# A change to a kernel

A Trainium2 kernel in raw Bass. Each change is traced through the code before it is run; then its result is given, and at the end why.

## The inputs

From the reference program:

~~~python
D_MODEL = 1024
BATCH = 1
SEQ = 256
DEPTH = 2
CHUNK = 64
N_MEM = 256
NORM_EPS = 1e-6
NEG_BIG = -1e30
GATE_CLIP = 60.0
MIX_WIDTH = D_MODEL
POOL_WIDTH = MIX_WIDTH // 2
POOL_WINDOWS = (2, 4, 8, 16)
POOL_GROUPS = len(POOL_WINDOWS)
POOL_GROUP_DIM = POOL_WIDTH // POOL_GROUPS
REC_WIDTH = MIX_WIDTH - POOL_WIDTH
REC_EXPAND = 128
REC_HEADS = REC_WIDTH // REC_EXPAND
REC_HEAD_DIM = REC_WIDTH // REC_HEADS
ATT_HEADS = 16
ATT_HEAD_DIM = MIX_WIDTH // ATT_HEADS
BAND_CHUNKS = 8
BAND = (BAND_CHUNKS + 1) * CHUNK
REL_CLIP = 256
MEM_HEADS = 4
MEM_HEAD_DIM = D_MODEL // MEM_HEADS
FF_DIM = 4 * D_MODEL
N_EVEN = (DEPTH + 1) // 2
N_ODD = DEPTH // 2
N_A_LAYERS = DEPTH // 2
N_B_LAYERS = DEPTH - N_A_LAYERS
HEAD_DIM = 64
SB_HEADS = D_MODEL // HEAD_DIM
SWA_Q_HEADS = D_MODEL // HEAD_DIM
SWA_KV_HEADS = 4
SWA_GROUP = SWA_Q_HEADS // SWA_KV_HEADS
WINDOW = 128
Q_BLOCK = 128
D_FF = 2816
ROPE_THETA = 10000.0
RMS_EPS = 1e-6
FFN_RES_SCALE = 0.5
def setup_inputs(seed=0):
    out = dict(first_inputs(seed))
    for name, value in second_inputs(seed + 1).items():
        if name != "x":
            out[name + "_2"] = value
    return out
def setup_inputs(seed=0):
    import zlib
    import numpy as np
    out = dict(_drawn_inputs(seed))
    spreads = {}
    factors = {'rec_out_gain': 2.774,
     'rel_bias': 4.163,
     'ffn1_norm_2': 8.0,
     'mix_norm_2': 8.0,
     'ffn2_norm_2': 8.0,
     'kv_norm_2': 8.0,
     'swa_sinks_2': 200.0,
     'final_norm_2': 23.749}
    for name, (base, spread) in spreads.items():
        noise = np.random.default_rng([zlib.crc32(name.encode()), seed]).standard_normal(out[name].shape)
        drawn = base * np.exp(spread * noise) if base else spread * noise
        out[name] = __import__('jax').numpy.asarray(drawn.astype(out[name].dtype))
    for name, factor in factors.items():
        out[name] = (out[name] * factor).astype(out[name].dtype)
    return out
~~~

## The kernel

This version passes the check below. Parts that the changes do not touch are left out, as marked.

~~~python
from contextlib import ExitStack
import numpy as np
import concourse.bass as bass
from concourse import mybir
P = 128
S = 256
TB = S // P
D = 1024
KT = D // P
CH = 256
RAW = 3
RING = 3
# ... lines 13 to 15 left out
LOWEST = -3e38
REL = 256
# ... lines 18 to 24 left out
PAIRS = 8
HALVED = 2
PARTS = ("v0", "v1", "q0", "k0", "q1", "k1", "q2", "k2", "q3", "k3", "v2", "v3")
SCORES_BEHIND = {4: 0, 5: 1, 6: 2, 7: 3, 8: 4, 9: 5, 10: 6, 11: 7}
TURNS_BEHIND = {5: 0, 6: 1, 7: 2, 8: 3, 9: 4, 10: 5, 11: 6, 12: 7}
# ... lines 30 to 33 left out
        self.chunk, self.copied, self.added = chunk, copied, added
        self.hid, self.hid_hi, self.up, self.head, self.ctx, self.rot, self.front, self.summed = hid, hid_hi, up, head, ctx, rot, front, summed
def constants():
# ... lines 37 to 63 left out
    swa = []
    for b in range(TB):
        qq = q[b][:, None]
        kk = tok[None, :]
        seen = slice(0, (b + 1) * P)
        swa.append(np.where((qq - kk >= 0) & (qq - kk < 128), 0.0, NEG)[:, seen])
    t["swa"] = np.concatenate(swa, 1)
    t["strict"] = (i[:, None] < i[None, :])
    half = 32
    freq = np.float32(10000.0) ** (-np.arange(half, dtype=np.float32) / np.float32(half))
    ang = tok.astype(np.float32)[None, :] * freq[:, None].astype(np.float32)
    t["cos"] = np.tile(np.cos(ang), (4, 1))
    t["sin"] = np.tile(np.sin(ang), (4, 1))
    turn = np.zeros((P, P))
    for d in range(P):
        if d % 64 < half:
            turn[d + half, d] = -1.0
# ... lines 81 to 88 stand in the diff
def build(nc, a, out):
    f32 = mybir.dt.float32
# ... lines 91 to 99 left out
    def sem(name):
        return ctx.enter_context(nc.semaphore(name))
    with ctx:
# ... lines 103 to 113 left out
        ident = sb("ident", [P, P])
        zeros = sb("zeros", [P, 512], bf16)
# ... lines 116 to 120 left out
        Y = ctx.enter_context(nc.psum_tensor("Y", [P, 4, 512], f32))
        C = ctx.enter_context(nc.psum_tensor("C", [P, 4, 512], f32))
        used = [0]
        def room(cols, start=None):
            at = used[0] if start is None else start
            used[0] = at + cols
            assert used[0] <= 15872
            return arena[:, at:at + cols]
        def tiles(ap, n):
            return ap.rearrange("p (a b) -> p a b", a=n)
# ... lines 131 to 146 left out
        pool_w = tiles(room(4 * P), 4)
# ... lines 148 to 154 left out
        first_row, first_ones = scores[0:1, 0:D], scores[0:1, D:D + P]
        room(0, 0)
# ... lines 157 to 164 stand in the diff
        pr = [pr_all[:, i * 2 * S:(i + 1) * 2 * S] for i in range(3)]
        pT = [pT_all[:, i * 2 * S:(i + 1) * 2 * S] for i in range(3)]
        mask = room(SEEN)
        a_stat = tiles(room(5 * 32), 5)
        sinks = room(32)
# ... lines 170 to 176 stand in the diff
        rounded = mem_hl.rearrange("p a b c -> p (a b c)")
        keep_h, keep_l = ([tiles(rounded[:, (2 * k + i) * 2 * SEEN:(2 * k + i + 1) * 2 * SEEN], 2) for i in range(2)] for k in range(2))
        suffix_r, minus_r = (rounded[:, 8 * SEEN + k * P:8 * SEEN + (k + 1) * P] for k in range(2))
# ... lines 180 to 186 stand in the diff
        loaded = [sem(f"loaded{i}") for i in range(RAW)]
        hi_split = sem("hi_split")
# ... lines 189 to 197 left out
        x_ready = sem("x_ready")
# ... lines 199 to 218 left out
        stick_in, swa_in = sem("stick_in"), sem("swa_in")
# ... lines 220 to 235 left out
        scores_scaled = sem("scores_scaled")
        scores_max = sem("scores_max")
        probs_ready = sem("probs_ready")
        probs_scaled = sem("probs_scaled")
        probs_turned = sem("probs_turned")
        probs_copied = sem("probs_copied")
        probs_used = sem("probs_used")
# ... lines 243 to 249 stand in the diff
        fold_exp = sem("fold_exp")
        soft_ready = sem("soft_ready")
# ... lines 252 to 256 left out
        def weight(name, l):
            return a[name] if l is None else a[name][l]
        def col(name, l, c, off=0):
            first = c * CH + off
            return weight(name, l).rearrange("(k p) n -> p k n", p=P)[:, :, bass.ds(first, CH)]
        def wide_col(name, l, c):
            part, first = c % 2 * 512, c // 2 * 512
            return weight(name, l)[part:part + 512, first:first + 512].rearrange("(k p) n -> p k n", p=P)
        def source(spec):
            name, l, c, kind, _ = spec
            return wide_col(name, l, c) if kind == "W" else col(name, l, c)
        def row(name, l, r, off=0):
# ... lines 269 to 298 left out
        net = [("norm", "at"), ("even_cols", even_cols, even_to), ("even",), ("rows", "w_out_ab", 0),
# ... lines 300 to 318 left out
        N_REL, N_GLU = FF // CH, DFF // CH
# ... lines 320 to 346 left out
        before, so_far = [], dict(norm=0, rms=0, xn=0, turned=0, x=0, y=0, chunk=0, copied=0, hid=0,
                                  hid_hi=0, up=0, head=0, ctx=0, rot=0, front=0, summed=0, added=0)
# ... lines 349 to 353 left out
        att_added = [at.added for s, at in before if s[0] == "att"]
# ... lines 355 to 357 left out
        for s, at in before:
            if s[0] in ("post", "meanwhile"):
                gain_done.append((x_ready, at.x + TB))
            if s[0] in ("norm", "even_cols", "meanwhile"):
                gain_done.append((xn_ready, 2 * (at.xn + TB)))
        def behind_post(at):
# ... lines 364 to 369 stand in the diff
            return C[:, h % 4, :]
        def halves_of(pair):
# ... lines 372 to 391 left out
        def qkv_half(j, i, kind):
            to, parts, size = qkv_to[j][:, i, :], [Y[:, i, k * S:(k + 1) * S] for k in range(2)], 64 ** -0.5 if PARTS[j][0] == "q" else 1.0
# ... lines 394 to 405 left out
        def _(sp):
# ... lines 407 to 418 left out
            for s, at in before:
# ... lines 420 to 441 left out
                elif s[0] == "relu_ff":
                    l, end = s[1], n + 2 * N_REL - 1
# ... lines 444 to 450 left out
                elif s[0] == "swiglu":
                    wi, wo, l, end = s[1] + "_w_in_2", s[1] + "_w_out_2", s[2], n + 3 * N_GLU - 1
# ... lines 453 to 461 left out
                elif s == ("norm", "out"):
                    for b in range(TB):
                        for i in range(2):
                            sp.wait_ge(xn_ready, 2 * (at.xn + b) + i + 1)
                            part = slice(i * 512, (i + 1) * 512)
# ... lines 467 to 469 left out
        def _(pool):
            for i, factor in enumerate((1, 4, -4)):
                nc.gpsimd.memset(eps[:, i:i + 1], factor * EPS)
# ... lines 473 to 482 stand in the diff
            for s, at in before:
# ... lines 484 to 500 left out
                        pool.dma_start(to, src).then_inc(even_in, 16)
# ... lines 502 to 513 stand in the diff
                        nc.gpsimd.memset(tiles(bias[i], 2)[64:P, :, 192:S], NEG).then_inc(bias_masked, 1)
                    table = a["rel_reversed"]
                    def load_bias(p):
                        if p >= 2:
                            pool.wait_ge(scores_scaled, at.head + 2 * p - 2)
                        to = tiles(bias[p % 2], 2)
                        first = 2 * p * (2 * REL + 1) + REL - S + 1
                        for q, keys in ((0, S), (64, 192)):
                            src = bass.AP(table.tensor, first + q, [[1, 64], [2 * REL + 1, 2], [1, keys]])
                            pool.dma_start(to[q:q + 64, :, 0:keys], src).then_inc(bias_in[p % 2], 16)
                    load_bias(0)
                    load_bias(1)
# ... lines 526 to 532 stand in the diff
                        pool.dma_start(to, src).then_inc(stick_in, 16)
                    pool.wait_ge(stick_in, 48)
                    nc.gpsimd.tensor_scalar(unseen_b[:], mask[:, 0:P], -1.0, -NEG, ALU.add, ALU.mult).then_inc(unseen_ready, 1)
                    nc.gpsimd.tensor_copy(ident_b[:], ident[:]).then_inc(unseen_ready, 1)
        @block.scalar
        def _(act):
            seq = [0]
            def again(ins):
                seq[0] += 1
                ins.then_inc(act_seq, 1)
                act.wait_ge(act_seq, seq[0])
            def exp_and_ln():
                nc.scalar.preload_act_table_set("natural_log_exp_and_others")
            def hi(n, t=None):
# ... lines 547 to 552 left out
                nc.scalar.activation(w_hi[:, n % RING, :], raw[:, n % RAW, :], ACT.Copy).then_inc(hi_split, 1)
            def hi_front(n):
                act.wait_ge(half_in[n], 16)
                nc.scalar.activation(w_hi[:, n, 0:1024], raw[:, n, 0:1024], ACT.Copy).then_inc(half_hi, 1)
            def hi_back(n):
                act.wait_ge(loaded[n], 16)
                nc.scalar.activation(w_hi[:, n, 1024:2048], raw[:, n, 1024:2048], ACT.Copy).then_inc(hi_split, 1)
            def guess(src, b, at, shift=0):
                j = 2 * at.rms + b
                nc.scalar.activation(xn[:, b, :], src, ACT.Square, accum_out=stat[:, 0, j:j + 1]).then_inc(squared, 1)
# ... lines 563 to 566 left out
                nc.scalar.activation(stat[:, 2, j:j + 1], stat[:, 1, j:j + 1], ACT.Exp, scale=-0.5).then_inc(guessed, 1)
            def norm_guess(to, at, behind_rows=False):
                for b in range(TB):
# ... lines 570 to 575 left out
                    else:
                        act.wait_ge(x_ready, at.x - 1 + b)
                    guess(mem_x[:, b, :] if to == "mem" else x[:, b, :], b, at)
            def norm_hi(to, at, banks, blocks=range(TB)):
                for b in blocks:
                    for h in range(2):
                        act.wait_ge(xt_ready, at.turned + 2 * b + h + 1)
                        nc.scalar.activation((mem_h if to == "mem" else at_h)[:, 4 * h:4 * h + 4, b * P:(b + 1) * P],
                                             tiles(banks[:, 2 * b + h, :], 4), ACT.Copy).then_inc(at_hi, 1)
            def x_guess(b, at, shift=0):
                act.wait_ge(x_ready, at.x - 1 + b)
                guess(x[:, b, :], b, at, shift)
            def y_guess(b, at, shift=0):
                if b == 0:
                    act.wait_ge(y_ready, at.y)
# ... lines 591 to 605 stand in the diff
                if late:
                    hi(then.chunk - 2 + AHEAD)
# ... lines 608 to 634 left out
            def copied(i, specs, to, at):
                if specs[i][3] == "W":
                    if to[i] is not None:
                        first = (i - 1) % 4
                        act.wait_ge(chunk_done, at.chunk + i + 1)
                        nc.scalar.activation(to[i], C[:, first:first + 2, :], ACT.Copy).then_inc(cols_copied, 2)
# ... lines 641 to 648 left out
            def part_copied(i, kind, at):
# ... lines 650 to 658 left out
                else:
                    act.wait_ge(chunk_done, at.chunk + i + 1)
                    to, parts, size = qkv_half(i, 1, kind)
                    nc.scalar.activation(to, parts[0], ACT.Copy, scale=size).then_inc(half_copied, 1)
            def first_half_copied(i, kind, at):
                act.wait_ge(half_done, first_halves(at) + i - 1)
                to, parts, size = qkv_half(i, 0, kind)
# ... lines 666 to 757 left out
            def contexts(i, at, kind):
                if kind == "stick":
                    act.wait_ge(weights_used, 2 * i + 2)
                else:
                    act.wait_ge(probs_used, at.head + (i + 1 if kind == "mem" else 2 * i + 2))
                if kind == "mem":
                    nc.scalar.activation(at_h[:, 2 * i:2 * i + 2, :], tiles(ctx_bank(kind, i), 2), ACT.Copy).then_inc(ctx_hi, 1)
                elif kind == "band":
                    nc.scalar.activation(tiles(att_pair(0, i), 2), backwards(att_bank(i)), ACT.Copy).then_inc(ctx_hi, 1)
                else:
                    nc.scalar.activation(att_pair(0, i), att_bank(i), ACT.Copy).then_inc(ctx_hi, 1)
            def mem_att(specs, to, at):
                n, h0 = at.chunk, at.head
                def mem_exps(i):
                    act.wait_ge(scores_max, h0 + i + 1)
                    if i >= 3:
                        act.wait_ge(probs_turned, h0 + i - 2)
                    for b in range(TB):
                        j = 2 * i + b
                        last = nc.scalar.activation(pr[i % 3][:, b * S:(b + 1) * S], mem_bank(i)[:, b * S:(b + 1) * S], ACT.Exp,
                                                    bias=a_stat[:, 0, j:j + 1], scale=0.0625, accum_out=a_stat[:, 1, j:j + 1])
                    last.then_inc(probs_ready, 1)
                def mem_out(k):
                    act.wait_ge(probs_turned, h0 + k + 1)
                    if k >= 2:
                        act.wait_ge(probs_used, h0 + k - 1)
                    nc.scalar.activation(pT[k % 2], turn_bank(k), ACT.Copy).then_inc(probs_copied, 1)
# ... lines 785 to 801 left out
                mem_out(3)
                contexts(2, at, "mem")
# ... lines 804 to 820 stand in the diff
                def query(c):
                    act.wait_ge(chunk_done, n + c + 1)
                    if c < 2:
                        nc.scalar.activation(to[c], key_banks(c)[:, :, 0:S], ACT.Copy).then_inc(half_copied, 1)
                    else:
                        nc.scalar.activation(to[c], tiles(part_bank(c), 2), ACT.Copy).then_inc(cols_copied, 1)
# ... lines 827 to 830 left out
                exps("swa", 0, at)
                hi(n + 4)
                exps("swa", 1, at)
                query(2)
                exps("swa", 2, at)
                hi(n + 5)
                exps("swa", 3, at)
                query(3)
                contexts(0, at, "swa")
                exps("swa", 4, at)
# ... lines 841 to 843 left out
                exps("swa", 5, at)
                contexts(3, at, "swa")
                exps("swa", 6, at)
                exps("swa", 7, at)
# ... lines 848 to 853 left out
            def softplus(p):
                for h in (2 * p, 2 * p + 1):
                    act.wait_ge(folded, h + 1)
                    nc.scalar.activation(band_sc[h % 4], band_sc[h % 4], ACT.Exp, scale=-1.0).then_inc(fold_exp, 1)
# ... lines 858 to 888 left out
                            exps("band", SCORES_BEHIND[j - 1], at)
# ... lines 890 to 895 left out
            def even_cols_(specs, to, at):
                f = f_t.rearrange(flat)
                for i in range(len(specs)):
# ... lines 899 to 923 left out
                    elif i == 8:
# ... lines 925 to 931 left out
                        for g in range(4):
                            last = nc.scalar.activation(hid_pairs[0][:, g, :], Y[:, 2 + g // 2, g % 2 * S:(g % 2 + 1) * S], ACT.Copy,
                                                        scale=pscale[:, g:g + 1])
                        last.then_inc(mix_hi, 1)
            def even(at):
                act.wait_ge(decays_ready, 1)
                nc.scalar.activation(f_h, tiles(f_t.rearrange(flat), 4), ACT.Copy).then_inc(decays_hi, 1)
                for l in range(1 + len(LEVELS)):
# ... lines 940 to 942 left out
                    bank = 2 * (l % 2)
# ... lines 944 to 947 left out
                    nc.scalar.activation(to, sums, ACT.Exp).then_inc(level_exp, 1)
# ... lines 949 to 955 left out
                nc.scalar.activation(h_stat[:, 2, :], h_stat[:, 1, :], ACT.Exp, scale=-0.5).then_inc(rec_guessed, 1)
                hi(at.chunk + 1 + AHEAD)
                for b in range(TB):
                    act.wait_ge(rec_turned, b + 1)
                    nc.scalar.activation(at_h[:, 4:8, b * P:(b + 1) * P], tiles(C[:, b, :], 4), ACT.Copy).then_inc(rec_hi, 1)
            act.wait_ge(setup, 1)
            exp_and_ln()
            for i, (s, at) in enumerate(before):
                behind = net[i - 2 if net[i - 1][0] == "add" else i - 1][0] in ("rows", "att", "swa", "relu_ff", "swiglu")
                if s == ("norm", "same") or s[0] == "post" and net[i + 1] == ("norm", "ahead"):
                    continue
# ... lines 967 to 973 stand in the diff
                    post(at, behind)
# ... lines 975 to 980 left out
                elif s[0] == "rows":
                    rows(at, 2 if s[1] == "w_out_ab" else 0, 2 if net[i + 1][0] == "post" else 3)
# ... lines 983 to 996 left out
        def _(dve):
            V = nc.vector
            seq = [0]
            def again(ins):
                seq[0] += 1
                ins.then_inc(dve_seq, 1)
                dve.wait_ge(dve_seq, seq[0])
            def lo(n, t=None):
                if n >= N_CHUNKS:
                    return
                dve.wait_ge(hi_split, n + 1 if t is None else t * 6 + (n + 1))
# ... lines 1008 to 1100 left out
            def add_ahead(factor, at, then, doubled):
                add(factor, at, [0])
                norm_scale("at", then, [0], 0, 2)
                add(factor, at, [1])
                norm_lo("at", then, C, [0])
                if doubled:
                    lo_part(then.chunk - 1 + AHEAD, 0)
                    norm_scale("at", then, [1], 0, 2)
                    norm_lo("at", then, C, [1])
                    lo_part(then.chunk - 1 + AHEAD, 1).then_inc(lo_split, 1)
                    return
                lo_part(then.chunk - 1 + AHEAD, 0)
                norm_scale("at", then, [1], 0, 2)
                lo_part(then.chunk - 1 + AHEAD, 1).then_inc(lo_split, 1)
                norm_lo("at", then, C, [1])
# ... lines 1116 to 1129 left out
            def add(factor, at, blocks=range(TB)):
# ... lines 1131 to 1140 left out
            def added(i, to, at):
                dve.wait_ge(half_copied, at.added + i + 1)
                V.tensor_tensor(to[i], two_banks(i)[:, :, S:2 * S], to[i], ALU.add).then_inc(cols_added, 1)
            def part_added(i, k, kind, at):
                dve.wait_ge(half_copied, at.added + 2 * (i - 2) + k + 1)
                to, parts, size = qkv_half(i, k, kind)
# ... lines 1147 to 1240 left out
            def mem_att(at):
                n, h0 = at.chunk, at.head
                def mem_max(i):
                    two = slice(2 * i, 2 * i + 2)
                    dve.wait_ge(scores_ready, h0 + i + 1)
                    if i >= 2:
                        dve.wait_ge(probs_ready, h0 + i - 1)
                    V.reduce_max(a_stat[:, 4, two], tiles(mem_bank(i), 2), X).then_inc(scores_scaled, 1)
                    dve.wait_ge(scores_scaled, h0 + i + 1)
                    V.tensor_scalar(a_stat[:, 0, two], a_stat[:, 4, two], -0.0625, None, ALU.mult).then_inc(scores_max, 1)
                def mem_shares(k):
                    two = slice(2 * k, 2 * k + 2)
                    dve.wait_ge(probs_ready, h0 + k + 1)
# ... lines 1254 to 1269 left out
                added(3, q_to, at)
# ... lines 1271 to 1274 left out
                for i in range(4):
                    contexts(i, at, "mem")
# ... lines 1277 to 1283 stand in the diff
                    dve.wait_ge(scores_ready, h0 + h + 1)
                    if h >= 4:
# ... lines 1286 to 1311 stand in the diff
                    dve.wait_ge(probs_turned, at.head + h + 1)
                    if h >= 4:
                        dve.wait_ge(probs_used, at.head + h - 3)
                    V.tensor_copy(head_pT[h % 4], C[:, 2 + h % 2, 0:SEEN]).then_inc(probs_copied, 1)
            def swa(at):
                n, bank = at.chunk, lambda h: C[:, h % 2, :]
                def query_added(c):
                    dve.wait_ge(half_copied, at.added + c + 1)
                    V.tensor_tensor(q_to[c], key_banks(c)[:, :, S:2 * S], q_to[c], ALU.add).then_inc(cols_added, 1)
                lo(n + 2)
                query_added(0)
                rope_(qT, 0, at.rot, 0)
                query_added(1)
                dve.wait_ge(sink_ready, 1)
                maxima("swa", 0, at, bank)
# ... lines 1327 to 1361 stand in the diff
                probs_out(7, at)
                lo(n + 7)
# ... lines 1364 to 1366 left out
            def fold(p):
                for h in (2 * p, 2 * p + 1):
                    dve.wait_ge(z_ready, h + 1)
                    V.tensor_scalar(band_sc[h % 4].bitcast(i32), stick_bank(h)[:, 0:SEEN].bitcast(i32), 0x7FFFFFFF, None,
                                    ALU.bitwise_and).then_inc(folded, 1)
            def keeps(p):
                for h in (2 * p, 2 * p + 1):
                    dve.wait_ge(soft_ready, h + 1)
                    V.scalar_tensor_tensor(pair_pr[p % 3][:, h % 2, :], stick_bank(h)[:, 0:SEEN], 0.0, band_sc[h % 4],
                                           ALU.max, ALU.add).then_inc(keep_ready, 1)
# ... lines 1377 to 1383 left out
            def att(kind, at):
                if kind == "band":
                    dve.wait_ge(bias_masked, 2)
                for j in range(15):
# ... lines 1388 to 1392 left out
                    if p is not None:
                        if kind == "band":
                            maxima("band", p, at, lambda h: C[:, h % 2, :])
                        else:
                            fold(p)
                    if kind == "band" and j - 1 in TURNS_BEHIND:
                        probs_out(TURNS_BEHIND[j - 1], at)
                    for k in CONTEXTS_BEHIND.get(j - 1, ()) if j != 12 else ():
# ... lines 1401 to 1407 stand in the diff
                    if 2 <= j <= 9:
                        part_added(j, 0, kind, at)
                    if j == 11 and kind == "band":
                        contexts(4, at, kind)
                    lo(at.chunk + j + AHEAD)
            def rope_(t, c, done, bank=None):
                turned_to = Y[:, c if bank is None else bank, :]
                cos, sin = (rope[:, i:i + 1, :].broadcast_to([P, 2, S]) for i in range(2))
                dve.wait_ge(turned, done + c + 1)
                if c >= 1:
                    dve.wait_ge(rotated, done + c)
                V.tensor_tensor(tiles(rot[0], 2), halves(t, c), cos, ALU.mult)
                again(V.tensor_tensor(tiles(rot[1], 2), tiles(turned_to, 2), sin, ALU.mult))
                V.tensor_tensor(halves(t, c), tiles(rot[0], 2), tiles(rot[1], 2), ALU.add).then_inc(rotated, 1)
            def key_added(to, at):
# ... lines 1423 to 1429 stand in the diff
                norm_scale("same", at)
# ... lines 1431 to 1434 left out
            def even_cols_(n, at):
                f = f_t.rearrange(flat)
                by_block = lambda t: t[:, None, :].broadcast_to([P, TB, 512])
                for i in range(n):
# ... lines 1439 to 1456 left out
                    elif i == 5:
                        dve.wait_ge(even_in, 16 * 7)
                        by_head = g_t.rearrange("p b (h d) -> p (b h) d", h=4)
                        V.tensor_tensor(by_head, by_head, og[:, None, :].broadcast_to([P, 8, P]), ALU.mult).then_inc(gated, 1)
# ... lines 1461 to 1464 left out
                    elif i == 7:
                        V.tensor_tensor(tiles(xn[:, 0, :], 2), tiles(exp_f, 2), by_block(lb), ALU.mult).then_inc(lb_scaled, 1)
# ... lines 1467 to 1478 left out
            def even(at):
                dve.wait_ge(decays_hi, 1)
                V.tensor_tensor(f_l, tiles(f_t.rearrange(flat), 4), f_h.bitcast(f32), ALU.subtract).then_inc(decays_lo, 1)
                for l in range(2 + len(LEVELS)):
# ... lines 1483 to 1497 left out
                    if l >= 1:
                        dve.wait_ge(level_score, l + 1)
                        bank = 2 * (l % 2)
# ... lines 1501 to 1564 left out
        def _(pe):
            mm = nc.tensor.matmul
# ... lines 1567 to 1814 left out
            def relu_ff(at, same):
# ... lines 1816 to 1818 left out
                def down(j, t=None, blocks=range(TB), parts=range(2)):
                    end = j == N_REL - 1
# ... lines 1821 to 1860 left out
            def swiglu(at, same):
# ... lines 1862 to 1871 left out
                def down(j, t=None, blocks=range(TB), parts=range(2)):
                    pe.wait_ge(hid_lo, at.hid + j + 1 if t is None else t * 2 + (at.hid + j + 1))
                    end = j == N_GLU - 1
# ... lines 1875 to 1908 left out
            def mem_att(specs, at):
                h0 = at.head
# ... lines 1911 to 1919 left out
                def mem_turn(k):
                    pe.wait_ge(probs_scaled, h0 + k + 1)
                    pe.wait_ge(cols_added, at.added + 3)
                    if k >= 2:
                        pe.wait_ge(probs_copied, h0 + k - 1)
# ... lines 1925 to 1927 left out
                def mem_context(k):
                    pe.wait_ge(probs_copied, h0 + k + 1)
                    for half in range(2):
                        for kb in range(2):
                            first = k * S + half * P
# ... lines 1933 to 1953 left out
            def scores(kind, p, at, bank):
                for b, (first, end) in enumerate(SEEN_BLOCKS):
                    for h in (2 * p, 2 * p + 1):
                        keys = half_of(kT, h) if kind == "band" else kdup[64 * (h % 2):64 * (h % 2) + 64, h // 4, :]
                        last = mm(bank(h)[:, first:end], half_of(qT, h)[:, b * P:(b + 1) * P], keys[:, 0:end - first],
# ... lines 1959 to 1972 stand in the diff
                    for h in (2 * p, 2 * p + 1):
                        last = mm(to[64 * (h % 2):64 * (h % 2) + 64, kb * P:S], vt[:, kb, value(h) * 64:value(h) * 64 + 64],
# ... lines 1975 to 1977 left out
            def swa(at):
                n = at.chunk
                split = at.turned - 4
                def query(c, half):
                    if half == 0:
                        pe.wait_ge(rotated, at.rot + c - 1)
                    col_chunk(n + c, "T", at_h, at_l, part_bank(c), some=[half])
                def turn(c):
                    if c < 2:
                        pe.wait_ge(cols_added, at.added + c + 1)
                    else:
                        pe.wait_ge(cols_copied, at.copied + c - 1)
# ... lines 1990 to 1995 stand in the diff
                def pair_context(p):
                    pe.wait_ge(probs_copied, at.head + 2 * p + 2)
                    if p in (5, 6):
                        pe.wait_ge(scores_scaled, at.head + 2 * PAIRS)
# ... lines 2000 to 2002 left out
                def part_rows(r, b):
                    if r == 0:
                        if b == 0:
                            pe.wait_ge(rotated, at.rot + 4)
                        else:
                            pe.wait_ge(ctx_lo, at.ctx + 5)
# ... lines 2009 to 2019 stand in the diff
                two_lo(n, at_hl, key_banks(0))
# ... lines 2021 to 2086 left out
            def att(kind, specs, at):
# ... lines 2088 to 2092 left out
                for j in range(14):
# ... lines 2094 to 2113 left out
                    for p in CONTEXTS_BEHIND.get(j, ()):
                        pe.wait_ge(cols_copied, c0 + p // 2 + 1)
                        pe.wait_ge(weights_ready if kind == "stick" else probs_copied, (0 if kind == "stick" else at.head) + 2 * p + 2)
                        if p in (5, 6):
                            pe.wait_ge(weights_ready if kind == "stick" else scores_scaled, 14 if kind == "stick" else at.head + 16)
# ... lines 2119 to 2121 left out
                    if j in SCORES_BEHIND:
# ... lines 2123 to 2126 left out
                        else:
                            if p >= 1:
                                pe.wait_ge(scores_scaled, at.head + 2 * p)
                            scores("band", p, at, lambda h: C[:, h % 2, :])
                    if j in TURNS_BEHIND:
# ... lines 2132 to 2138 stand in the diff
            def rope_(t, c, bank):
# ... lines 2140 to 2146 stand in the diff
                front_part(n, at_h, at_l, 0, Y[:, 0, :], split, (0, 2, 1))
                pe.wait_ge(x_ready, at.x)
# ... lines 2149 to 2151 left out
                front_part(n, at_h, at_l, 1, Y[:, 0, :], split, (0, 1, 2)).then_inc(chunk_done, 1)
                two_block(n + 1, at_hl, key_banks(1), 1, split)
# ... lines 2154 to 2165 stand in the diff
                    if i == 3:
                        pe.wait_ge(cols_copied, at.copied + 1)
# ... lines 2168 to 2190 left out
            def even(at):
# ... lines 2192 to 2203 left out
                for l in range(2 + len(LEVELS)):
# ... lines 2205 to 2231 left out
                    if l >= 1:
# ... lines 2233 to 2236 left out
                        bank = 2 * (l % 2)
# ... lines 2238 to 2245 left out
                for b in range(TB):
                    for h in range(4):
                        head = slice(h * P, (h + 1) * P)
# ... lines 2249 to 2319 left out
~~~

## The check

Each version is built for the chip and then run in the instruction-level simulator with its race detector on. The run must end, and the outputs must be finite and agree with the reference within bounds. A version can fail by a data race, a semaphore race, a deadlock, NaN or inf, wrong values, a read of memory that it has not written, or a refusal by the build. The simulator fills memory that was never written with NaN and refuses most reads of bytes that still belong to an earlier tile. The race detector takes semaphore waits and drains, with what follows from them, as order. Queue order serves between TensorE's matmuls and transposes, except in the row-tile case below; on another engine it does not order a compute instruction's write after an earlier compute instruction's read, whatever the distance. It also counts as data races, when nothing orders them, two engines on one PSUM bank and 32-partition quadrant, reads included; two matmuls from different row tiles of one tiling mode into one bank and quadrant; and two Pool instructions in which different Q7 cores both read or both write the same 16 partitions, the cores being counted from each operand's start partition. A wait on an engine's compute instruction covers its earlier compute instructions. Most reads of SBUF or PSUM bytes last written under another tensor's name are refused, padding included.

## Change 1, to the kernel above

~~~diff
--- before.py
+++ after.py
@@ -81,8 +81,6 @@
         else:
             turn[d - half, d] = 1.0
     t["turn"] = turn
-    t["low"] = np.concatenate([np.eye(64), np.zeros((64, 64))], 0) @ np.concatenate([np.eye(64), np.eye(64)], 1)
-    t["high"] = np.concatenate([np.zeros((64, 64)), np.eye(64)], 0) @ np.concatenate([np.eye(64), np.eye(64)], 1)
     t["suffix"] = -1.0 * (i[:, None] >= i[None, :])
     t["minus"] = -np.ones((P, P))
     return {k: np.ascontiguousarray(v, dtype=np.float32) for k, v in t.items()}
@@ -157,8 +155,9 @@
         qT, kT = (tiles(room(8 * S), 8) for _ in range(2))
         vt = tiles(room(TB * D), TB)
         SEEN = 3 * P
+        SINKED = SEEN + 2
         front = room(2 * SEEN + 4 * S)
-        pr_all = room(3 * 2 * SEEN)
+        pr_all = room(3 * 2 * SINKED)
         pT_all = room(3 * 2 * S)
         bias = [front[:, 2 * SEEN + i * 2 * S:2 * SEEN + (i + 1) * 2 * S] for i in range(2)]
         sc = [front[:, i * SEEN:(i + 1) * SEEN] for i in range(2)]
@@ -170,7 +169,7 @@
         suffix_c, minus_c = (room(P) for _ in range(2))
         rope_at = used[0]
         rope = tiles(room(2 * S), 2)
-        turn_c, low_c, high_c = (room(P) for _ in range(3))
+        turn_c = room(P)
         rot = [room(2 * S) for _ in range(2)]
         kdup = tiles(room(4 * S), 4)
         mem_kT = tiles(room(8 * S, rope_at), 8)
@@ -180,7 +179,9 @@
         pair_pr = [tiles(pr_all[:, i * 2 * SEEN:(i + 1) * 2 * SEEN], 2) for i in range(3)]
         head_pT = [pT_all[:, i * SEEN:(i + 1) * SEEN] for i in range(4)]
         band_sc = sc + [room(SEEN) for _ in range(2)]
-        swa_sc = sc + [front[:, i * SEEN:(i + 1) * SEEN] for i in (2, 3)]
+        swa_sc = [front[:, i * SINKED:(i + 1) * SINKED] for i in range(4)]
+        swa_pr = [tiles(pr_all[:, i * 2 * SINKED:(i + 1) * 2 * SINKED], 2) for i in range(3)]
+        sink_cols = [tiles(front[:, i * 2 * SINKED:(i + 1) * 2 * SINKED], 2)[:, :, P:SINKED:P + P + 1] for i in range(2)]
         relu = [front[:, i * 2 * S:(i + 1) * 2 * S] for i in range(3)]
         full = pr
         total = pT
@@ -243,7 +244,7 @@
         sink_ready = sem("sink_ready")
         ctx_hi, ctx_lo = sem("ctx_hi"), sem("ctx_lo")
         turned, rotated = sem("turned"), sem("rotated")
-        kdup_ready, kdup_copied = sem("kdup_ready"), sem("kdup_copied")
+        kdup_in, sinks_put = sem("kdup_in"), sem("sinks_put")
         unseen_ready = sem("unseen_ready")
         z_ready = sem("z_ready")
         folded = sem("folded")
@@ -364,6 +365,7 @@
             return Counts(at.norm + 1, at.rms + 1, at.xn, at.turned, at.x + 2, at.y, at.chunk, at.copied, at.hid,
                           at.hid_hi, at.up, at.head, at.ctx, at.rot, at.front, at.summed, at.added)
         SEEN_BLOCKS = ((0, P), (P, SEEN))
+        SINKED_BLOCKS = ((0, P), (P + 1, SEEN + 1))
         def backwards(ap):
             return ap.rearrange("p (a b) -> p a b", b=P)[:, :, ::-1]
         def stick_bank(h):
@@ -473,10 +475,10 @@
             nc.gpsimd.memset(zeros[:], 0.0).then_inc(setup, 1)
             nc.gpsimd.memset(first_ones, 1.0).then_inc(first_ones_set, 1)
             pool.dma_start(ident[:], a["ident"]).then_inc(ident_in, 16)
-            def scale(k, share_no):
+            def scale(k, share_no, probs, blocks):
                 pool.wait_ge(shares_ready, share_no)
-                for b, (first, end) in enumerate(SEEN_BLOCKS):
-                    p = pair_pr[k % 3][:, :, first:end]
+                for b, (first, end) in enumerate(blocks):
+                    p = probs[k % 3][:, :, first:end]
                     share = a_stat[:, 2, 4 * k + b:4 * k + 4:2][:, :, None].broadcast_to([P, 2, end - first])
                     last = nc.gpsimd.tensor_tensor(p, p, share, ALU.mult)
                 last.then_inc(probs_scaled, 2)
@@ -502,12 +504,26 @@
                 elif s[0] == "kv_cols":
                     pool.wait_ge(x_ready, at.x)
                     for to, src in ((rope[:, 0, :], a["cos"]), (rope[:, 1, :], a["sin"]), (turn_c, a["turn"]),
-                                    (low_c, a["low"]), (high_c, a["high"]), (mask, a["swa"]),
+                                    (mask, a["swa"]),
                                     (sinks[:, 0:16], a["swa_sinks_2"][0].partition_broadcast(P))):
                         pool.dma_start(to, src).then_inc(swa_in, 16)
                 elif s[0] == "swa":
+                    pool.wait_ge(rotated, at.rot)
+                    for row in range(2):
+                        for odd in range(2):
+                            pool.dma_start(kdup[64 * row:64 * row + 64, odd:4:2, :], kT[64 * odd:64 * odd + 64, 0:2, :]).then_inc(kdup_in, 16)
+                    pool.wait_ge(sink_ready, 1)
+                    def put_sinks(p):
+                        if p >= 2:
+                            pool.wait_ge(probs_ready, at.head + 2 * p - 2)
+                        by_block = sinks[:, 16 + 2 * p:18 + 2 * p][:, :, None].broadcast_to([P, 2, 2])
+                        nc.gpsimd.tensor_copy(sink_cols[p % 2], by_block).then_inc(sinks_put, 1)
+                    put_sinks(0)
+                    put_sinks(1)
                     for k in range(PAIRS):
-                        scale(k, PAIRS + k + 1)
+                        if k + 2 < PAIRS:
+                            put_sinks(k + 2)
+                        scale(k, PAIRS + k + 1, swa_pr, SINKED_BLOCKS)
                 elif s[0] == "att" and s[1] == "band":
                     pool.wait_ge(x_ready, at.x)
                     for i in range(2):
@@ -526,7 +542,7 @@
                     for k in range(PAIRS):
                         if k + 2 < PAIRS:
                             load_bias(k + 2)
-                        scale(k, k + 1)
+                        scale(k, k + 1, pair_pr, SEEN_BLOCKS)
                 elif s[0] == "att":
                     pool.wait_ge(x_ready, at.x)
                     for to, src in ((mask[:, 0:P], a["strict"]), (suffix_c, a["suffix"]), (minus_c, a["minus"])):
@@ -591,15 +607,11 @@
                 else:
                     act.wait_ge(chunk_done, at.chunk)
                 guess(Y[:, 2 * b:2 * b + 2, :], b, at, shift)
-            def add_ahead(then, doubled):
+            def add_ahead(then):
                 x_guess(0, then)
                 hi(then.chunk - 1 + AHEAD)
                 norm_hi("at", then, C, [0])
                 x_guess(1, then)
-                if doubled:
-                    act.wait_ge(kdup_ready, 1)
-                    nc.scalar.activation(kdup, C[:, 2:4, :].rearrange("p a (b c) -> p (a b) c", b=2), ACT.Copy) \
-                        .then_inc(kdup_copied, 1)
                 norm_hi("at", then, C, [1])
             def post_ahead(at, then, banks, late):
                 y_guess(0, at)
@@ -804,17 +816,17 @@
                 contexts(3, at, "mem")
             def exps(kind, p, at):
                 h0 = at.head
-                seen = band_sc if kind == "band" else swa_sc
+                seen, probs = (band_sc, pair_pr) if kind == "band" else (swa_sc, swa_pr)
                 if p >= 3:
                     act.wait_ge(probs_turned, h0 + 2 * p - 4)
-                act.wait_ge(scores_max, h0 + 2 * p + 2)
+                if kind == "swa":
+                    act.wait_ge(sinks_put, p + 1)
                 for h in (2 * p, 2 * p + 1):
-                    for b, (first, end) in enumerate(SEEN_BLOCKS):
+                    act.wait_ge(scores_scaled, h0 + h + 1)
+                    for b, (first, end) in enumerate(SEEN_BLOCKS if kind == "band" else ((0, P + 1), (P + 1, SINKED))):
                         j = 2 * h + b
-                        last = nc.scalar.activation(pair_pr[p % 3][:, h % 2, first:end], seen[h % 4][:, first:end], ACT.Exp,
+                        last = nc.scalar.activation(probs[p % 3][:, h % 2, first:end], seen[h % 4][:, first:end], ACT.Exp, scale=-1.0,
                                                     bias=a_stat[:, 0, j:j + 1], accum_out=a_stat[:, 1, j:j + 1])
-                    if kind == "swa" and h % 2 == 1:
-                        last = nc.scalar.activation(a_stat[:, 3, 4 * p:4 * p + 4], a_stat[:, 3, 4 * p:4 * p + 4], ACT.Exp)
                     last.then_inc(probs_ready, 1)
             def swa(to, at):
                 n = at.chunk
@@ -967,7 +979,7 @@
                 elif s == ("norm", "ahead") and net[i - 1][0] == "post":
                     post_ahead(before[i - 1][1], at, Y if net[i + 1][0] == "relu_ff" else C, net[i - 2][0] == "rows")
                 elif s == ("norm", "ahead"):
-                    add_ahead(at, net[i + 1][0] == "swa")
+                    add_ahead(at)
                 elif s[0] == "norm":
                     norm(s[1], at, behind)
                 elif s[0] == "post":
@@ -1277,7 +1289,6 @@
             def maxima(kind, p, at, bank):
                 h0 = at.head
                 seen = band_sc if kind == "band" else swa_sc
-                four = slice(4 * p, 4 * p + 4)
                 if kind == "band":
                     dve.wait_ge(bias_in[p % 2], 32 * (p // 2 + 1))
                 for h in (2 * p, 2 * p + 1):
@@ -1286,26 +1297,18 @@
                         dve.wait_ge(probs_ready, h0 + h - 3)
                     for b, (first, end) in enumerate(SEEN_BLOCKS):
                         if kind == "band":
-                            added, size = bias[p % 2][:, h % 2 * S + (1 - b) * P:h % 2 * S + S], 1.0
+                            added, size, least = bias[p % 2][:, h % 2 * S + (1 - b) * P:h % 2 * S + S], -1.0, -LOWEST
+                            to = seen[h % 4][:, first:end]
                         else:
-                            added, size = mask[:, first:end], 0.125
+                            added, size, least = mask[:, first:end], -0.125, sinks[:, 16 + h:17 + h]
+                            to = seen[h % 4][:, first + b:end + b]
                         ins = V.tensor_tensor_reduce(
-                            out=seen[h % 4][:, first:end], in0=bank(h)[:, first:end], in1=added, scale=size,
-                            scalar=LOWEST, op0=ALU.add, op1=ALU.max, accum_out=a_stat[:, 4, 2 * h + b:2 * h + b + 1])
+                            out=to, in0=bank(h)[:, first:end], in1=added, scale=size,
+                            scalar=least, op0=ALU.add, op1=ALU.min, accum_out=a_stat[:, 0, 2 * h + b:2 * h + b + 1])
                     ins.then_inc(scores_scaled, 1)
-                dve.wait_ge(scores_scaled, h0 + 2 * p + 2)
-                if kind == "swa":
-                    sink = [sinks[:, k + 2 * p:k + 2 * p + 2][:, :, None].broadcast_to([P, 2, 2]) for k in (0, 16)]
-                    m = tiles(a_stat[:, 0, four], 2)
-                    again(V.scalar_tensor_tensor(m, tiles(a_stat[:, 4, four], 2), -1.0, sink[1], ALU.mult, ALU.min))
-                    V.tensor_tensor(tiles(a_stat[:, 3, four], 2), m, sink[0], ALU.add).then_inc(scores_max, 2)
-                else:
-                    V.tensor_scalar(a_stat[:, 0, four], a_stat[:, 4, four], -1.0, None, ALU.mult).then_inc(scores_max, 2)
-            def shares(kind, p, at):
+            def shares(p, at):
                 four = slice(4 * p, 4 * p + 4)
                 dve.wait_ge(probs_ready, at.head + 2 * p + 2)
-                if kind == "swa":
-                    again(V.tensor_tensor(a_stat[:, 1, four], a_stat[:, 1, four], a_stat[:, 3, four], ALU.add))
                 V.reciprocal(a_stat[:, 2, four], a_stat[:, 1, four]).then_inc(shares_ready, 1)
             def probs_out(p, at):
                 for h in (2 * p, 2 * p + 1):
@@ -1327,35 +1330,35 @@
                 lo(n + 3)
                 rope_(qT, 1, at.rot, 1)
                 maxima("swa", 1, at, bank)
-                shares("swa", 0, at)
+                shares(0, at)
                 maxima("swa", 2, at, bank)
-                shares("swa", 1, at)
+                shares(1, at)
                 lo(n + 4)
                 probs_out(0, at)
                 maxima("swa", 3, at, bank)
-                shares("swa", 2, at)
+                shares(2, at)
                 rope_(qT, 2, at.rot, 0)
                 probs_out(1, at)
-                shares("swa", 3, at)
+                shares(3, at)
                 contexts(0, at, "swa")
                 maxima("swa", 4, at, bank)
                 probs_out(2, at)
                 rope_(qT, 3, at.rot, 1)
                 contexts(1, at, "swa")
                 lo(n + 5)
-                shares("swa", 4, at)
+                shares(4, at)
                 maxima("swa", 5, at, bank)
                 contexts(2, at, "swa")
                 probs_out(3, at)
                 maxima("swa", 6, at, bank)
                 contexts(3, at, "swa")
-                shares("swa", 5, at)
+                shares(5, at)
                 probs_out(4, at)
                 maxima("swa", 7, at, bank)
-                shares("swa", 6, at)
+                shares(6, at)
                 probs_out(5, at)
                 contexts(4, at, "swa")
-                shares("swa", 7, at)
+                shares(7, at)
                 contexts(5, at, "swa")
                 probs_out(6, at)
                 lo(n + 6)
@@ -1401,7 +1404,7 @@
                         contexts(k, at, kind)
                     if p is not None:
                         if kind == "band":
-                            shares("band", p, at)
+                            shares(p, at)
                         else:
                             keeps(p)
                             keeps_lo(p)
@@ -1423,7 +1426,7 @@
                 dve.wait_ge(half_copied, at.added + 1)
                 V.tensor_tensor(to, key_banks(1)[:, :, S:2 * S], to, ALU.add).then_inc(cols_added, 1)
             def rope_keys(at):
-                dve.wait_ge(swa_in, 16 * 7)
+                dve.wait_ge(swa_in, 16 * 5)
                 V.tensor_scalar(sinks[:, 16:32], sinks[:, 0:16], -1.0, None, ALU.mult).then_inc(sink_ready, 1)
                 rope_(kT, 0, at.rot - 1, 2)
             def kv_cols_(at):
@@ -1959,14 +1962,15 @@
                                   start=True, stop=True)
                         if b == 1:
                             last.then_inc(scores_ready, 1)
-            def turns(p, at):
+            def turns(p, at, probs=swa_pr):
                 for h in (2 * p, 2 * p + 1):
                     pe.wait_ge(probs_scaled, at.head + h + 1)
                     if h >= 2:
                         pe.wait_ge(probs_copied, at.head + h - 1)
                     for k in range(3):
+                        first = k * P + (k > 0 and probs is swa_pr)
                         last = nc.tensor.transpose(C[:, 2 + h % 2, k * P:(k + 1) * P],
-                                                   pair_pr[p % 3][:, h % 2, k * P:(k + 1) * P], ident[:])
+                                                   probs[p % 3][:, h % 2, first:first + P], ident[:])
                     last.then_inc(probs_turned, 1)
             def context(p, to, value, used):
                 for kb in range(2):
@@ -1990,6 +1994,8 @@
                     rope_(qT, c, c % 2)
                 def pair_scores(p):
                     pe.wait_ge(rotated, at.rot + p // 2 + 1)
+                    if p == 0:
+                        pe.wait_ge(kdup_in, 64)
                     if p >= 1:
                         pe.wait_ge(scores_scaled, at.head + 2 * p)
                     scores("swa", p, at, lambda h: C[:, h % 2, :])
@@ -2009,11 +2015,9 @@
                     pe.wait_ge(ctx_lo, at.ctx + 2 * r + 2)
                     row_chunk(n + 4 + r, [att_pair(0, 2 * r + k) for k in range(2)], [att_pair(1, 2 * r + k) for k in range(2)],
                               r == 0, r == 3, blocks=[b])
-                double(at)
                 two_block(n, at_hl, key_banks(0), 0, split)
                 pe.wait_ge(x_ready, at.x)
                 two_block(n + 1, at_hl, key_banks(1), 0, split, [0])
-                pe.wait_ge(kdup_copied, 1)
                 turn_block(1, at.xn, C)
                 two_block(n + 1, at_hl, key_banks(1), 0, split, [1])
                 two_block(n, at_hl, key_banks(0), 1, split)
@@ -2132,7 +2136,7 @@
                         if kind == "stick":
                             suffixes(TURNS_BEHIND[j])
                         else:
-                            turns(TURNS_BEHIND[j], at)
+                            turns(TURNS_BEHIND[j], at, pair_pr)
                 for b in range(TB):
                     for r in (2, 3):
                         att_rows(r, [b])
@@ -2140,7 +2144,7 @@
                 mm(Y[:, bank, :], turn_c, halves(t, c), start=True, stop=True).then_inc(turned, 1)
             def rope_keys(at):
                 pe.wait_ge(cols_added, at.added)
-                pe.wait_ge(swa_in, 16 * 7)
+                pe.wait_ge(swa_in, 16 * 5)
                 rope_(kT, 0, 2)
             def kv_cols_(at):
                 n, split = at.chunk, at.turned - 4
@@ -2154,12 +2158,6 @@
                 two_lo(n + 1, at_hl, key_banks(1), [0])
                 norm(at, C)
                 two_lo(n + 1, at_hl, key_banks(1), [1])
-            def double(at):
-                pe.wait_ge(rotated, at.rot)
-                for h in range(4):
-                    last = mm(C[:, 2 + h // 2, h % 2 * S:(h % 2 + 1) * S], low_c if h % 2 == 0 else high_c, kT[:, h // 2, :],
-                              start=True, stop=True)
-                last.then_inc(kdup_ready, 1)
             def even_cols_(specs, at):
                 for i in range(len(specs)):
                     cols(specs, at, [i])
~~~

### Trace

1. Hunks in order.
- Constants `low` and `high` go.
- `SINKED = 386`; `pr_all` becomes 3·2·386 = 2316 columns.
- `low_c` and `high_c` go, so `kdup` moves down 256 columns.
- New views `swa_sc`, `swa_pr`, `sink_cols`.
- Semaphores `kdup_in`, `sinks_put` replace `kdup_ready`, `kdup_copied`.
- `SINKED_BLOCKS` is added; Pool `scale` takes a buffer and blocks.
- Pool `kv_cols` issues five DMAs. Pool `swa` adds four DMAs into `kdup` and `put_sinks`.
- ACT `add_ahead` loses the copy out of `C[:, 2:4]`.
- ACT `exps` waits on `scores_scaled`, uses `scale=-1.0`, and drops the separate sink exponential.
- DVE `maxima` reduces with min straight into `a_stat[:, 0]`; both `scores_max` increments go. `shares` loses its kind.
- PE `turns` takes a buffer, `pair_scores` waits on `kdup_in`, and `double` with the `kdup_copied` wait goes.

2. Space. `front` has 768 + 1024 = 1792 columns and four score slots take 4·386 = 1544. `pair_pr` needs 2304 of 2316. `kdup` runs from `rope_at` + 512 + 128 + 1024 = 1664 to 2688. `mem_kT` covers 0 to 2048 and the two extra `band_sc` slots 2048 to 2816. `kdup` overlapped both before as well (1920 to 2944). No swa path printed uses those `band_sc` slots. `pr_all` grows by 12 columns, and the later allocations restart at `rope_at + 2048`.

3. Is `kdup` filled correctly? For `odd=0`, `kdup[64*row:64*row+64, 0:4:2, :]` takes `kT[0:64, 0:2, :]`, giving heads 0 and 2; `odd=1` takes rows 64 to 127 into heads 1 and 3. Both row halves are written. Partitions step through dim 0 only. Pool first waits `rotated, at.rot`, the value `double` used. Four DMAs give 64, and PE waits `kdup_in, 64` before the first score. Waiting for the whole total meets the Trainium skill's DMA page, where only the full increments prove that data landed.

4. What did the removed PE waits guard? `double` waited for `rotated`, which also covered DVE's read of Y bank 2 in the key rope. The remaining chain into `swa` uses `pe.wait_ge(x_ready, at.x)` before `key_banks(1)`, and that DVE add comes after the key rope if the phases run as the names suggest. The `kdup_copied` wait protected C banks 2 and 3 as written by `double`, whose write is gone too, and PE's reads of `kdup`, which `kdup_in` now guards. `key_banks` and the inner waits of `two_block` are left out, so this closes only as far as printed.

5. Sink columns. `tiles(front[...], 2)[:, :, P:SINKED:P + P + 1]` picks columns 128 and 385 of each head: shape [P, 2, 2], the same as `by_block`. DVE writes 0:128 and 129:385; ACT reads (0,129) and (129,386). Every byte read has a writer. `put_sinks(2)` waits `probs_ready` at head+2, so pair 0 has been read; `put_sinks(7)` waits head+12, pair 5. ACT waits `sinks_put, p + 1`. At k=0 Pool waits for pair 0's exponentials before `scale(0)`, which needs the same pair, so there is no cycle.

6. Could the first two puts come too early? They wait only for `rotated` and `sink_ready`, so they may run during the block that precedes `swa`. `relu` lies in `front`, but the second program names `swiglu`, whose buffers are left out. It stays an open risk, not a finding.

7. Arithmetic. Taking the op as (in0 + in1)·scale, it yields −s with minimum min(−s, −sink) = −m. ACT computes exp(s − m), and for the sink column exp(sink − m), so `accum_out` holds the whole denominator. Band starts from 3e38. The exact place of `scale` and the legality of a pointer `scalar` are not on a line printed, and the Trainium skill does not give this builder's rule; a [P,1] fp32 pointer is otherwise an ordinary Vector operand.

8. Slots. DVE waits `probs_ready, h0 + h - 3` for h ≥ 4, so head 4 waits for head 0's read. ACT's wait `scores_scaled, h0 + h + 1` covers both blocks of that head. PE transposes read 0, 129 and 257, which match the scaled ranges; with `pair_pr` they read 0, 128, 256. `swa_in` totals 80 = 16·5 on both waiters.

9. Who still waits on `scores_max`? `exps` no longer does. `mem_exps` does: `act.wait_ge(scores_max, h0 + i + 1)` with `h0 = at.head`. The only producer left is `mem_max`, adding 1 per head. Earlier each band or swa phase added 2·8 = 16, matching what that phase adds to `head`; band waits such as `at.head + 16` show that count.

10. Take memory attention, band, memory attention. The first has h0 = 0 and leaves `scores_max` at 4. Band moves `head` from 4 to 20 and now adds nothing. The second waits for 20 + 0 + 1 = 21, while DVE's first `mem_max` makes it 5. DVE then waits for `probs_ready` in `mem_shares(0)`, which ACT never gives. That is a certain stop. If memory attention ran only before band, h0 would be 0 and 4 would suffice.

11. Which order holds? The phase list is left out. Printed signs favour a later memory phase. `mem_att` carries `h0` everywhere, while the stick phase uses bare counts (`z_ready, h + 1`). `relu_ff` takes a layer index. `mem_kT` is kept apart from `kT` and the band score slots and shares room only with the second program's rope. These are signs, not proof.

12. Weighing. The copies, sink columns and slots hold as printed. The `scores_max` count no longer follows `head`, and any memory attention after band stops for ever, on every schedule. It would be met before swa's early sink puts. The forecast is a deadlock, with doubt resting on the unseen phase order.

Verdict before the run: it deadlocks (chance of passing: 36 in 100).

### Result

The version deadlocked.

~~~text
DeadlockException: Deadlock detected!
simulate(): machine quiescent with 21 timeline(s) still parked — deadlock:
  core 0 I-1623: parked on SemWait { wait: SyncWait { sync_type: semaphore, id: 189, ant_name: Some("scores_max"), wait_mode: sem_ge_imm, wait_value: Some(21), wait_reg: None }, receive_overhead_ns: 8 }
  core 0 I-243: parked on SemWait { wait: SyncWait { sync_type: semaphore, id: 104, ant_name: Some("lo_split"), wait_mode: sem_ge_imm, wait_value: Some(92), wait_reg: None }, receive_overhead_ns: 0 }
  core 0 I-3643: parked on SemWait { wait: SyncWait { sync_type: semaphore, id: 190, ant_name: Some("probs_ready"), wait_mode: sem_ge_imm, wait_value: Some(21), wait_reg: None }, receive_overhead_ns: 7 }
[cut]
~~~

## Trying a fix

Steps 9 and 10 found it: the parked `scores_max` 21 is `mem_exps` with `h0` 20. `probs_ready` 21 is likely DVE behind it, and `lo_split` 92 a knock-on. Memory needs a counter still following `head`: `scores_scaled`, raised once the negated maximum exists.

~~~diff
--- before.py
+++ after.py
@@ -782,5 +782,5 @@
                 n, h0 = at.chunk, at.head
                 def mem_exps(i):
-                    act.wait_ge(scores_max, h0 + i + 1)
+                    act.wait_ge(scores_scaled, h0 + i + 1)
                     if i >= 3:
                         act.wait_ge(probs_turned, h0 + i - 2)
@@ -1258,7 +1258,6 @@
                     if i >= 2:
                         dve.wait_ge(probs_ready, h0 + i - 1)
-                    V.reduce_max(a_stat[:, 4, two], tiles(mem_bank(i), 2), X).then_inc(scores_scaled, 1)
-                    dve.wait_ge(scores_scaled, h0 + i + 1)
-                    V.tensor_scalar(a_stat[:, 0, two], a_stat[:, 4, two], -0.0625, None, ALU.mult).then_inc(scores_max, 1)
+                    again(V.reduce_max(a_stat[:, 4, two], tiles(mem_bank(i), 2), X))
+                    V.tensor_scalar(a_stat[:, 0, two], a_stat[:, 4, two], -0.0625, None, ALU.mult).then_inc(scores_scaled, 1)
                 def mem_shares(k):
                     two = slice(2 * k, 2 * k + 2)
~~~

Band and memory still add 16 and 4 to `scores_scaled`, so the second memory phase finds 21 after its first negated maximum. `again` orders the reduction before the negation, and a wait on the latter covers both. Space is unchanged. A left-out wait on `scores_max` would still stop. The swa phase likely never ran in the failed version, so its early sink puts or the removed `rotated` wait may yet show a race. Chance of passing: 76 in 100.

The patched version failed with a data race.

~~~text
RaceCondition: Single-core race (core 0)
WRITE(arena) without proper synchronization with prior op WRITE(arena) which is Pool instruction #88, but this WRITE is only synchronized with Pool instructions through #74.
Prior Instruction I-772 :  PL TensorCopy wait:S[sink_ready]>=1 out=[dt.float32@arena_set+6272:[[15872, 128], [386, 2], [257, 2]]] in=[dt.float32@arena_set+12348:[[15872, 128], [1, 2], [0, 2]]]  update:S[sinks_put]++1
Current Instruction I-2461 : ACT Activation wait:S[chunk_done]>=211 out=[dt.float32@arena_set+6144:[[15872, 128], [1, 512]]] in=[dt.float32@Y_set:[[2048, 128], [1, 512]], 0, 1, 0] func=ActivationFunctionType.Silu  update:S[cols_copied]++1
~~~

### A second try, on top of the first

The first fault is gone: the run passed the second memory phase, and a fault it hid now shows, the one step 6 left open. I-772 is `put_sinks(0)`: `front` starts at 6144, so its first sink column is 6272. I-2461, a Silu at `chunk_done` 211, writes columns 6144 to 6655, likely the `swiglu` before `swa`. Pool waits only for `rotated` and `sink_ready`, both reached in the key rope, and nothing orders the puts against that block's use of `front`. The removed copy into `kdup` followed `x_guess(1, then)`, hence the residual add; the new Pool work lost that order. Pool has to wait for `x_ready` at `at.x`, as PE does in `swa`. Placed before the `kdup` DMAs, the wait restores their old order too.

~~~diff
--- before.py
+++ after.py
@@ -509,4 +509,5 @@
                         pool.dma_start(to, src).then_inc(swa_in, 16)
                 elif s[0] == "swa":
+                    pool.wait_ge(x_ready, at.x)
                     pool.wait_ge(rotated, at.rot)
                     for row in range(2):
~~~

The add reads sums that need every product of the preceding block, so `x_ready` at `at.x` follows the Silu writes and DVE's reads of `front`. PE waits for the same count before any score, and the add needs nothing from this Pool phase, so no cycle appears. No increment or column changes. Doubt remains over later swa races and the values, which no run has reached. Chance of passing: 77 in 100.

The patched version passed the check.

The patched version passed the simulator's check and was not run on a chip. It cures both faults and keeps the change. The wait for `x_ready` also holds back the `kdup` copies, which the race message did not name: more order than it asked for, and an overlap given up. That the Silu belongs to `swiglu` is a guess. That the residual add follows the last use of `front` in that block rests on left-out lines; the run that passed reported no race there. `scores_max` is left idle on the printed lines; its declaration could go.

## Why change 1 failed

A cumulative wait must ask for a count that the remaining increments reach. Before the change, `maxima` added 16 per band or swa phase, which kept the counter level with `at.head`. A chip would stop too: by the Trainium skill's page on debugging hangs, an unsatisfiable semaphore wait is a hang.

Compute writes that a change moves to another engine, or adds there, must be ordered after the last user of their bytes, by a wait or an explicit drain, their own or one that already covers them; between TensorE's own matmuls and transposes queue order serves, except in the row-tile case. Earlier, DVE wrote the swa scores behind its own residual add.

The trace in hindsight. The forecast was right. Steps 9 and 10 decided it, and their 21 matches the message exactly. Step 11 took the phase order from signs; the message settles that a memory attention runs after 20 heads. One of those signs was misstated: `mem_kT` shares room not only with `rope` but also with `turn_c`, `rot` and the first part of `kdup`, as the counts in step 2 show. Step 6 saw the second fault and left it open; the second run turned it into a data race, met only after memory attention, as step 12 ordered the two. Step 7's reading of `scale` as applied to the sum was a guess. The patched version keeps those lines and its values passed, which settles it for the simulator only. Step 4 closed only as far as printed; the run that passed reported no race there.

To carry over. When a change removes increments of a semaphore counted across phases, list every remaining wait on it, in other phases too, and recompute each target from the increments left instead of from a shared counter such as `at.head`. When it moves compute writes to another engine or adds them there, see that they are ordered after the last user of those bytes, by a wait or an explicit drain, a new one or one that already covers them; between TensorE's own matmuls and transposes queue order serves, except in the row-tile case.
